# A change to a kernel

A Trainium2 kernel in raw Bass for eight cores. Each change is traced through the code before it is run; then its result is given, and at the end why.

## The inputs

From the reference program:

~~~python
D_MODEL = 2048
BATCH = 1
SEQ = 512
DEPTH = 1
MIX_WIDTH = D_MODEL
GLA_HEADS = 4
GLA_DV = MIX_WIDTH // 2 // GLA_HEADS
GLA_DK = GLA_DV // 2
GLA_RANK = 16
GLA_TAU = 16.0
GLA_CHUNK = 64
ATT_HEADS = 16
ATT_HD = (MIX_WIDTH - GLA_HEADS * GLA_DV) // ATT_HEADS
DILATED_PATTERNS = ((128, 1), (512, 4), (2048, 16))
PEER_NKEYS = 128
PEER_EXPERTS = PEER_NKEYS * PEER_NKEYS
PEER_HEADS = 8
PEER_TOPK = 16
PEER_DQ = 256
PEER_TOKEN_BLOCK = 64
EPS = 1e-6
NEG = -1e30
GLA_QK = GLA_HEADS * GLA_DK
GLA_V = GLA_HEADS * GLA_DV
ATT_W = ATT_HEADS * ATT_HD
IN_SPLITS = (GLA_QK, GLA_QK, GLA_V, GLA_V, GLA_RANK, GLA_RANK, ATT_W, ATT_W, ATT_W)
IN_WIDTH = sum(IN_SPLITS)
kernel_name = "hymba_gla_dilated_peer_encoder"
_drawn_inputs = setup_inputs
def setup_inputs(seed: int = 0) -> dict:
    key = jax.random.key(seed)
    ks = jax.random.split(key, 20)
    nrm = lambda k, shape, scale: jax.random.normal(k, shape, jnp.float32) * scale
    L = DEPTH
    return {
        "x": nrm(ks[0], (BATCH, SEQ, D_MODEL), 1.0),
        "norm1_g": 1.0 + nrm(ks[1], (L, D_MODEL), 0.02),
        "w_in": nrm(ks[2], (L, D_MODEL, IN_WIDTH), D_MODEL ** -0.5),
        "gla_gate_up_f": nrm(ks[3], (L, GLA_RANK, GLA_QK), GLA_RANK ** -0.5),
        "gla_gate_bias_f": nrm(ks[4], (L, GLA_QK), 0.1),
        "gla_gate_up_b": nrm(ks[5], (L, GLA_RANK, GLA_QK), GLA_RANK ** -0.5),
        "gla_gate_bias_b": nrm(ks[6], (L, GLA_QK), 0.1),
        "gla_norm_g": 1.0 + nrm(ks[7], (L, GLA_DV), 0.02),
        "att_norm_g": 1.0 + nrm(ks[8], (L, ATT_W), 0.02),
        "w_out": nrm(ks[9], (L, MIX_WIDTH, D_MODEL), MIX_WIDTH ** -0.5),
        "norm2_g": 1.0 + nrm(ks[10], (L, D_MODEL), 0.02),
        "peer_w_q": nrm(ks[11], (L, D_MODEL, PEER_HEADS * PEER_DQ), D_MODEL ** -0.5),
        "peer_sub_keys": nrm(ks[12], (L, PEER_HEADS, 2, PEER_NKEYS, PEER_DQ // 2), (PEER_DQ // 2) ** -0.5),
        "peer_u": nrm(ks[13], (L, PEER_EXPERTS, D_MODEL), D_MODEL ** -0.5),
        "peer_v": nrm(ks[14], (L, PEER_EXPERTS, D_MODEL), 0.5),
        "final_norm_g": 1.0 + nrm(ks[15], (D_MODEL,), 0.02),
    }
def setup_inputs(seed=0):
    import zlib
    import numpy as np
    out = dict(_drawn_inputs(seed))
    spreads = {}
    factors = {}
    for name, (base, spread) in spreads.items():
        noise = np.random.default_rng([zlib.crc32(name.encode()), seed]).standard_normal(out[name].shape)
        drawn = base * np.exp(spread * noise) if base else spread * noise
        out[name] = __import__('jax').numpy.asarray(drawn.astype(out[name].dtype))
    for name, factor in factors.items():
        out[name] = (out[name] * factor).astype(out[name].dtype)
    return out
~~~

## The kernel

This version passes the check below. Parts that the changes do not touch are left out, as marked.

~~~python
from contextlib import ExitStack
import concourse.bass as bass
import numpy as np
from concourse import mybir
F32 = mybir.dt.float32
F32R = mybir.dt.float32r
U32 = mybir.dt.uint32
ALU = mybir.AluOpType
ACT = mybir.ActivationFunctionType
AX = mybir.AxisListType
CORES = 8
P = 128
# ... lines 13 to 17 left out
D = 2048
KD = D // P
HEADS, DK, DV, RANK = 4, 128, 256, 16
DVT = DV // P
ATT_HEADS, HD = 16, 64
PAIRS = ATT_HEADS // 2
# ... lines 24 to 29 left out
BLOCK = 512
QUARTER = 4
XT = KD // QUARTER
LAST = QUARTER - 1
# ... lines 34 to 38 left out
def places(name):
    return tuple(m for m, n in enumerate(ORDER) if n == name)
M_AV, M_GV = (places("av0"), places("av1")), (places("gv0"), places("gv1"))
M_GATE, M_GK, M_AK, M_AB, M_XT = places("gate")[0], places("gk"), places("ak"), places("ab"), places("xt")
M_GQ, M_GR0, M_GR1, M_AQ0, M_AQ1 = OWN_JOBS = (places("gq"), places("gr0"), places("gr1"), places("aq0"), places("aq1"))
OWN_BANKS = (4, 5, 4, 5, 4)
HEAD_BANKS = (3, 0, 1, 2)
M_OG, M_OA, M_Q = places("og"), places("oa"), places("q")[0]
H_END = M_OA[-1]
SPLIT = sorted([M_GATE, *M_GK, *M_AK, *M_AB, *M_XT, *M_AV[0], *M_AV[1]])
# ... lines 49 to 60 stand in the diff
H_BANKS, ATT_BANKS = (0, 1), (2, 3)
N2_BANKS = (6, 7, 0, 1)
GATHERS = [("u", r) for r in range(TOPK)]
for _r in range(ROUNDS - TOPK):
    GATHERS += [("v", _r), ("u", _r + TOPK)]
GATHERS += [("v", _r) for _r in range(ROUNDS - TOPK, ROUNDS)]
C_IDN, C_FOLD = 0, P
C_N1 = 2 * P
C_N2, C_ATT, C_GLA = C_N1 + KD, C_N1 + 2 * KD, C_N1 + 2 * KD + PAIRS
C_SLOPE = C_GLA + DVT
C_EARLIER, C_LATER = C_SLOPE + PAIRS, C_SLOPE + PAIRS + TT
# ... lines 72 to 81 left out
HALF_VALUES = AT * BLOCK
VALUES = HALF_VALUES + 2 * TT * HEADS * OWN
def bank_of(m):
    if m >= M_Q:
        return 2 + (m - M_Q) // 4 % 2
    for job, bank in zip(OWN_JOBS, OWN_BANKS):
        if m in job:
            return bank
    for job, bank in zip(M_GV, (5, 4)):
        if m in job:
            return bank
    if m in M_GK:
        return HEAD_BANKS[M_GK.index(m)]
    if m in M_AK:
        return (3, 2, 4, 4)[M_AK.index(m)]
    return 4
def turn_of(m):
    return LOADS.index(("w", m))
def turn_of_features(i):
    return LOADS.index(("x", i))
FIRST_HALF = KD + D // 2
# ... lines 103 to 138 left out
class Chain:
    def __init__(self, eng, sem):
        self.eng, self.sem, self.n = eng, sem, 0
    def __call__(self, ins):
        self.after(self.mark(ins))
    def mark(self, ins):
        self.n += 1
        ins.then_inc(self.sem, 1)
        return self.n
    def after(self, n):
        self.eng.wait_ge(self.sem, n)
def layer(nc, x_first, x_t, x_tok, x_own, weights, gate_w, peer_u, peer_v, sub_keys, table, gate_up, gate_mask, gate_add, scan_mask, dist, count,
          gain_f, out):
    with ExitStack() as ctx:
        def sb(name, shape, dt=F32):
            return ctx.enter_context(nc.sbuf_tensor(name, shape, dt))
        def sem(name):
            return ctx.enter_context(nc.semaphore(name))
        psum = ctx.enter_context(nc.psum_tensor("psum", [P, 8, T], F32))
        ring = sb("ring", [P, RING, D])
# ... lines 159 to 161 left out
        with nc.sbuf_tensor("w_parts", [P, MORE, D], F32R) as w_parts:
            pass
        ring_more = sb("ring_more", [P, MORE, D])
# ... lines 165 to 173 left out
        y_gla, y_att, y_gained = sb("y_gla", [P, PAIRS, OWN]), own_x[:, 0:PAIRS], own_x[:, PAIRS:KD]
# ... lines 175 to 203 left out
        x_first_t = work[:, 3072:3072 + KD + D]
# ... lines 205 to 221 left out
        x_out, gain_f_t, gain_row = work[:, 0:1024], work[:, 1024:2048], work[0:1, 3072:5120]
# ... lines 223 to 237 left out
        experts = tk(8)[:, 0:ROUNDS].bitcast(U32)
        gates, dots, weight, gelu = [tk(8)[:, 64 * n:64 * n + 64] for n in (1, 2, 3)] + [tk(9)[:, 0:64]]
        top_exp = tk(9)[:, 64:64 + ROUNDS]
        count_up = const[:, C_COUNT:C_COUNT + TOPK]
        small = tk(9)[:, 192:208]
        ss, r2, tk_neg, tk_sum, tk_inv = small[:, 0:2], small[:, 4:5], small[:, 5:6], small[:, 6:7], small[:, 7:8]
        ss_f, r_f, unused_root = small[:, 8:10], small[:, 12:13], small[:, 13:14]
        s_raw = [sem(f"s_raw{n}") for n in range(SLOTS)]
        s_gather = [sem(f"s_gather{n}") for n in range(FIRST_ONCE)]
        s_first_x, s_first_w = [[sem(f"{name}{i}") for i in range(2)] for name in ("s_first_x", "s_first_w")]
        s_first_hi, s_first_lo = sem("s_first_hi"), sem("s_first_lo")
        s_w_hi, s_w_lo, s_tile_done = sem("s_w_hi"), sem("s_w_lo"), sem("s_tile_done")
        s_table, s_gate_tables, s_att_tables, s_late_tables = [sem(n) for n in (
            "s_table", "s_gate_tables", "s_att_tables", "s_late_tables")]
        s_ones, s_act_hi, s_act_lo, s_own_x = sem("s_ones"), sem("s_act_hi"), sem("s_act_lo"), sem("s_own_x")
        s_x_square, s_x_added, s_r_sums, s_inverse, s_rms, s_r_twice = [sem(n) for n in (
            "s_x_square", "s_x_added", "s_r_sums", "s_inverse", "s_rms", "s_r_twice")]
        s_vector_step, s_scalar_step, s_pool_step = sem("s_vector_step"), sem("s_scalar_step"), sem("s_pool_step")
        s_rows_taken, s_turned, s_gq, s_gr, s_silu, s_aq_zero, s_aq = [sem(n) for n in (
            "s_rows_taken", "s_turned", "s_gq", "s_gr", "s_silu", "s_aq_zero", "s_aq")]
        s_gate_taken, s_ext, s_z, s_gate_log, s_la, s_cum, s_decay = [sem(n) for n in (
            "s_gate_taken", "s_ext", "s_z", "s_gate_log", "s_la", "s_cum", "s_decay")]
        s_v_rows, s_decayed, s_scores, s_at_copied, s_at_masked = [sem(n) for n in (
            "s_v_rows", "s_decayed", "s_scores", "s_at_copied", "s_at_masked")]
        s_weighed, s_mix, s_mix_hi, s_mix_lo, s_half_mixed, s_mixed = [sem(n) for n in (
            "s_weighed", "s_mix", "s_mix_hi", "s_mix_lo", "s_half_mixed", "s_mixed")]
        s_head_square, s_head_inverse, s_head_rms, s_gla_y = [sem(n) for n in (
            "s_head_square", "s_head_inverse", "s_head_rms", "s_gla_y")]
        s_ak_taken, s_logits, s_biased, s_max, s_probs, s_probs_turned, s_counted, s_prob_sum = [sem(n) for n in (
            "s_ak_taken", "s_logits", "s_biased", "s_max", "s_probs", "s_probs_turned", "s_counted", "s_prob_sum")]
        s_values, s_y_gained, s_y_att = sem("s_values"), sem("s_y_gained"), sem("s_y_att")
        s_att_square, s_att_sum, s_att_inverse, s_att_rms, s_att_out = [sem(n) for n in (
            "s_att_square", "s_att_sum", "s_att_inverse", "s_att_rms", "s_att_out")]
        s_residual, s_h_part, s_h_rows, s_h_turned, s_h_summed, s_h_gain, s_h_square, s_square_folded, s_n2_turned = [sem(n) for n in (
            "s_residual", "s_h_part", "s_h_rows", "s_h_turned", "s_h_summed", "s_h_gain", "s_h_square", "s_square_folded", "s_n2_turned")]
        s_n2_inverse, s_n2_rms, s_n2, s_q_rows, s_q_turned, s_q_t, s_key_scores, s_key_taken = [sem(n) for n in (
            "s_n2_inverse", "s_n2_rms", "s_n2", "s_q_rows", "s_q_turned", "s_q_t", "s_key_scores", "s_key_taken")]
# ... lines 275 to 282 stand in the diff
        def gathered(eng, g):
            n = FIRST_GATHER + g
            eng.wait_ge(s_gather[place_of(n)], 16 * uses(n))
        def buffer(n):
            p = place_of(n)
            if p >= FIRST_PART:
                part = (*PARTS, *ONCE_PARTS)[p - FIRST_PART]
                return late[:, D * part:D * (part + 1)]
            return ring[:, p] if p < RING else ring_more[:, FREED[p - RING]]
        def features(i):
            return x_first_t[:, KD:KD + D] if i == 0 else buffer(turn_of_features(i))
        def gains_of(k):
            return x_first_t[:, k:k + 1]
        def place_free(eng, n):
# ... lines 297 to 300 left out
            elif last < FIRST_GATHER:
# ... lines 302 to 307 left out
                elif m in SPLIT:
                    eng.wait_ge(s_w_lo, SPLIT.index(m))
                else:
                    eng.wait_ge(s_tile_done, m + 1)
            else:
                what, r = GATHERS[last - FIRST_GATHER]
                eng.wait_ge(s_dot if what == "u" else s_v_round, r + 1)
        @block.sync
        def _(sp):
            for i in range(2):
                c, w = slice(FIRST_HALF * i, FIRST_HALF + D // 2 * i), slice(D // 2 * i, D // 2 * (i + 1))
                sp.dma_start(x_first_t[:, c], x_first[:, c]).then_inc(s_first_x[i], 16)
                sp.dma_start(buffer(0)[:, w], weights[0, :, w]).then_inc(s_first_w[i], 16)
            for n in range(1, FIRST_GATHER):
                place_free(sp, n)
                what, m = LOADS[n]
                if what == "x":
                    src = x_t[m - 1]
                elif m in M_XT:
                    src = x_tok[M_XT.index(m)]
                else:
                    src = gate_w if m == M_GATE else weights[m - sum(t < m for t in (M_GATE, *M_XT))]
# ... lines 330 to 338 stand in the diff
            link = Chain(pool, s_pool_step)
            pool.wait_ge(s_act_lo, QUARTER)
            pool.wait_ge(s_x_square, 2)
            pool.dma_start(up, gate_up).then_inc(s_gate_tables, 16)
            pool.dma_start(gmask, gate_mask).then_inc(s_gate_tables, 16)
            pool.dma_start(gadd, gate_add).then_inc(s_gate_tables, 16)
            pool.dma_start(scan_t, scan_mask).then_inc(s_gate_tables, 16)
# ... lines 346 to 348 left out
                pool.wait_ge(s_at_copied, 2 * (h + 1))
                for b in range(2):
                    for d in range(2):
                        nc.gpsimd.affine_select(out=at[:, b, d], in_=at[:, b, d], compare_op=ALU.is_ge, fill=0.0, base=-1 if b > d else 0,
                                                pattern=[[1 - 2 * d, OWN]], channel_multiplier=2 * d - 1).then_inc(s_at_masked, 1)
            pool.wait_ge(s_mix_lo, HEADS)
            pool.dma_start(dist_t, dist).then_inc(s_att_tables, 16)
# ... lines 356 to 368 stand in the diff
            for g, (what, r) in enumerate(GATHERS):
                n = FIRST_GATHER + g
                pool.wait_ge(s_experts, r // EIGHT + 1)
                place_free(pool, n)
                pool.indirect_dma_start(buffer(n), None, peer_u if what == "u" else peer_v,
                                        bass.IndirectOffsetOnAxis(experts[:, r:r + 1], 0)).then_inc(s_gather[place_of(n)], 16)
        @block.scalar
        def _(eng):
            link = Chain(eng, s_scalar_step)
            def split(m):
                n, w = turn_of(m), SPLIT.index(m)
# ... lines 380 to 383 left out
            def root(dst, inverted, count_of, done):
                eng.wait_ge(inverted, count_of)
                nc.scalar.activation(dst, dst, ACT.Sqrt).then_inc(done, 1)
# ... lines 387 to 394 left out
            def value_rows(b):
                eng.wait_ge(s_rms, 1)
                eng.wait_ge(s_tile_done, M_AV[b][-1] + 1)
                for s in range(AT):
                    nc.scalar.activation(vbuf[:, HALF_VALUES * b + BLOCK * s:HALF_VALUES * b + BLOCK * (s + 1)], psum[:, s], ACT.Copy, scale=r_tok[:, s:s + 1]).then_inc(s_v_rows, 1)
            def gate_logs(h):
# ... lines 401 to 405 left out
                link(nc.scalar.activation(la, la, ACT.Exp, scale=-1.0))
                nc.scalar.activation(la, la, ACT.Ln, bias=1.0).then_inc(s_gate_log, 1)
            def gate_exps(h):
# ... lines 409 to 413 left out
                for d in range(2):
                    block = in_time(decay[:, n, T * d:T * d + P])
                    link.mark(nc.scalar.activation(grow[:, d], block, ACT.Exp, bias=mid[:, n, 0, d:d + 1], scale=-1.0 / TAU))
                    last = link.mark(nc.scalar.activation(q_local[:, d], in_time(decay[:, n, T * d:T * d + P])[:, 0], ACT.Exp, bias=mid[:, n, 1, d:d + 1], scale=1.0 / TAU))
                link.after(last)
                nc.scalar.activation(decay[:, n], decay[:, n], ACT.Exp, scale=1.0 / TAU).then_inc(s_decay, 1)
            def copy_at(h):
# ... lines 421 to 425 left out
                for b in range(2):
                    nc.scalar.activation(at[:, b], psum[0:OWN, HEAD_BANKS[h], HALF * b:HALF * b + P].rearrange("p (d q) -> p d q", q=OWN),
                                         ACT.Copy, scale=r_twice[0:OWN, 2 * b:2 * b + 1]).then_inc(s_at_copied, 1)
# ... lines 429 to 436 left out
            def head_rows(b):
                root(g_r[:, b:b + 1], s_head_inverse, b + 1, s_head_rms)
                eng.wait_ge(s_head_rms, b + 1)
                nc.scalar.activation(rows[:, 0:256], psum[:, bank_of(M_GV[b][0]), 0:DV], ACT.Copy, scale=g_r[:, b:b + 1]).then_inc(s_rows_taken, 1)
# ... lines 441 to 443 left out
            def top_exps(b):
                eng.wait_ge(s_top, b + 1)
                nc.scalar.activation(top_exp[:, TOPK * b:TOPK * (b + 1)], top, ACT.Exp, bias=tk_neg, scale=r2, accum_out=tk_sum).then_inc(s_top_exp, 1)
            def squares(i):
                if i:
                    eng.wait_ge(s_x_added, i)
                nc.scalar.activation(sq, features(i), ACT.Square).then_inc(s_x_square, 1)
            def features_hi(k):
                nc.scalar.activation(act_hi[:, k], features(k // QUARTER)[:, BLOCK * (k % QUARTER):BLOCK * (k % QUARTER + 1)],
                                     ACT.Copy, scale=gains_of(k)).then_inc(s_act_hi, 1)
            eng.wait_ge(s_ones, 1)
            nc.scalar.activation(a_r, ones[:, 0:1], ACT.Copy)
            for n in range(2):
                eng.wait_ge(s_first_x[n], 16)
                for i in (2 * n, 2 * n + 1):
                    features_hi(i)
                eng.wait_ge(s_first_w[n], 16)
                for i in (2 * n, 2 * n + 1):
# ... lines 462 to 474 stand in the diff
            value_rows(0)
            gate_logs(0)
            split(M_GK[1])
            gate_exps(0)
            gate_logs(1)
            take_rows(0)
            split(M_GK[2])
# ... lines 482 to 511 left out
            split(M_AK[0])
            value_rows(1)
            split(M_AK[1])
# ... lines 515 to 517 left out
            split(M_AK[2])
            exps(1)
            split(M_AK[3])
# ... lines 521 to 523 left out
            for i in range(1, QUARTER):
                split(M_AB[i])
            for a in range(ALONE, PAIRS):
                exps(a)
            root(a_r, s_att_inverse, 1, s_att_rms)
            for i in range(2):
                eng.wait_ge(s_h_rows, i + 1)
                if i:
# ... lines 532 to 539 stand in the diff
                        eng.wait_ge(s_q_turned, b) if b else eng.wait_ge(s_turned, len(OWN_JOBS) + 2)
                        nc.scalar.copy(rows[:, :], psum[:, bank_of(M_Q + 4 * b)]).then_inc(s_q_rows, 1)
                        if 1 <= b < 3:
                            top_exps(b - 1)
                    if m == TURN_Q[b]:
                        eng.wait_ge(s_q_turned, b + 1)
                        if b:
# ... lines 547 to 552 stand in the diff
                            nc.scalar.activation(n2[:, BLOCK * j:BLOCK * (j + 1)], psum[:, N2_BANKS[j]], ACT.Copy, scale=r2).then_inc(s_n2, 1)
            for b in range(HEAD_BLOCKS):
                if b < 2:
                    top_exps(2 + b)
                c = slice(TOPK * b, TOPK * (b + 1))
                eng.wait_ge(s_dot, TOPK * (b + 1))
                nc.scalar.activation(gelu[:, c], dots[:, c], ACT.Gelu).then_inc(s_gelu, 1)
            for i in range(2):
                eng.wait_ge(s_gain_spread, i + 1)
                nc.scalar.copy(gain_f_t[:, BLOCK * i:BLOCK * (i + 1)], psum[:, 2 + i]).then_inc(s_gain_rows, 1)
            eng.wait_ge(s_n2_rms, 1)
            nc.scalar.activation(unused_root, r2, ACT.Sqrt)
            for i in range(2):
                eng.wait_ge(s_v_round, ROUNDS + i)
                if i:
# ... lines 568 to 573 stand in the diff
                return [w[:, SPLIT.index(m) % 2].rearrange("p (k c) -> p k c", c=columns) for w in (w_hi, w_lo)]
            def column_tile(m):
                hi, lo = parts(m, P)
                o = psum[:, bank_of(m)]
                if m == M_GATE:
                    for k in range(KD):
                        between(m, k)
# ... lines 581 to 592 left out
            def four_columns_tile(m, q):
                hi, lo = parts(m, BLOCK)
                for i in range(QUARTER):
                    between(m, i)
                    k = QUARTER * q + i
                    for j in (3, 0, 1, 2):
                        o, c = psum[:, AB_BANKS[j], 0:SEEN], slice(P * j, P * (j + 1))
                        if k == 0:
                            pe.wait_ge((s_biased, s_counted, s_y_att, s_ak_taken)[j], ALONE)
# ... lines 602 to 605 left out
            def row_tile(m, q):
                hi, lo = parts(m, BLOCK)
# ... lines 608 to 620 left out
            def mixed_tile(m):
                hi, lo = parts(m, BLOCK)
                j = M_XT.index(m)
                for f in range(QUARTER):
# ... lines 625 to 627 left out
                    o, c = psum[:, 6 + f // 2, 256 * (f % 2):256 * (f % 2 + 1)], slice(P * f, P * (f + 1))
# ... lines 629 to 635 left out
            def own_tile(m, first, last_part, features, bank, tokens):
                landed(pe, turn_of(m))
                tile_in = buffer(turn_of(m)).rearrange("p (k c) -> p k c", c=BLOCK)
# ... lines 639 to 643 left out
            def head_values(m, b, q):
                landed(pe, turn_of(m))
                tile_in = buffer(turn_of(m)).rearrange("p (k c) -> p k c", c=BLOCK)
                for i in range(QUARTER):
                    for e in range(2):
                        c = 256 * i + OWN * (2 * b + e)
                        last = nc.tensor.matmul(psum[OWN * e:OWN * (e + 1), bank_of(m), 0:DV], mixed(q)[:, c:c + OWN],
                                                tile_in[:, i, DV * e:DV * (e + 1)], start=(q == 0 and i == 0), stop=(q == LAST and i == LAST))
                last.then_inc(s_tile_done, 1)
            def out_tile(m, y, banks, first, closed):
                landed(pe, turn_of(m))
                tile_in = buffer(turn_of(m))
                for i in range(2):
                    for e in range(2):
                        c = 2 * e + i
                        last = nc.tensor.matmul(psum[OWN * e:OWN * (e + 1), banks[i]], y, tile_in[:, BLOCK * c:BLOCK * (c + 1)],
# ... lines 660 to 667 left out
            def before(m):
# ... lines 669 to 676 left out
                elif m == M_GR1[0]:
                    pe.wait_ge(s_gq, 1)
                elif m == M_AQ0[0]:
# ... lines 680 to 693 left out
                elif m == M_AK[1]:
                    pe.wait_ge(s_v_rows, 2 * AT)
                elif m == M_AK[2]:
                    pe.wait_ge(s_gla_y, 2)
                elif m == M_AK[3]:
# ... lines 699 to 702 left out
                    pe.wait_ge(s_gla_y, 2)
                elif m in M_OA:
                    if m == M_OA[0]:
                        pe.wait_ge(s_ak_taken, 2)
                    pe.wait_ge(s_y_gained, M_OA.index(m) + 1)
                elif M_Q <= m < M_Q + QUARTER:
                    pe.wait_ge(s_h_gain, m - M_Q + 1)
                elif m > M_Q + 4 and (m - M_Q) % 4 == 0:
                    pe.wait_ge(s_q_rows, (m - M_Q) // 4 - 1)
            def between(m, k):
                if m == LAST and k == LAST:
                    sum_squares()
                elif m == M_GK[0] and k == 6:
                    z(0)
                elif m == M_GK[1] and k == 3:
                    turn(0)
                elif m == M_GK[1] and k == 13:
                    z(2)
                elif m == M_GK[1] and k == 14:
                    scores(0)
                elif m == M_GK[2] and k == 5:
# ... lines 724 to 728 left out
                elif m == M_GK[3] and k == 9:
                    turn(1)
                elif m == M_AV[1][0] and k == 1:
                    turn(2)
                elif m == M_XT[2] and k == 2:
                    turn(3)
                elif m == M_AV[1][1] and k == 1:
# ... lines 736 to 754 stand in the diff
                elif m == M_OG[2]:
                    pair_a(3)
                elif m == M_OA[2]:
                    pair_b(3)
                elif m == M_OG[3]:
                    pair_c(3)
                elif m == M_OA[3]:
# ... lines 762 to 787 left out
            def tile(m):
                if m in SPLIT[1:]:
                    pe.wait_ge(s_w_lo, SPLIT.index(m))
                before(m)
                if m == M_GATE or m in M_GK or m in M_AK:
                    column_tile(m)
                elif m in M_AB:
                    four_columns_tile(m, M_AB.index(m))
                elif m in M_XT:
                    mixed_tile(m)
                elif m in M_OG:
                    k = M_OG.index(m)
                    out_tile(m, y_gla[:, k], H_BANKS, k == 0, k == PAIRS - 1)
                elif m in M_OA:
                    a = M_OA.index(m)
                    out_tile(m, y_gained[:, a], ATT_BANKS, a == 0, a == PAIRS - 1)
                elif m >= M_Q:
                    q = (m - M_Q) % 4
                    own_tile(m, q == 0, q == LAST, K_ORDER[q], bank_of(m), lambda k: h_gain[:, k])
                else:
                    for job in M_AV:
                        if m in job:
                            row_tile(m, job.index(m))
                    for b, job in enumerate(M_GV):
                        if m in job:
                            head_values(m, b, job.index(m))
                    for job, bank in zip(OWN_JOBS, OWN_BANKS):
                        if m in job:
                            q = job.index(m)
                            own_tile(m, q == 0, q == LAST, q, bank, lambda k: own_x[:, k])
# ... lines 818 to 832 left out
            def z(h):
# ... lines 834 to 836 left out
                c = slice(DK * h, DK * (h + 1))
# ... lines 838 to 856 left out
            def pair_b(a):
                pe.wait_ge(s_probs, a + 1)
                if a == ALONE:
                    pe.wait_ge(s_ak_taken, ALONE + 2)
# ... lines 861 to 865 left out
            def pair_c(a):
                pe.wait_ge(s_counted, a + 1)
                if a == ALONE:
                    pe.wait_ge(s_ak_taken, ALONE + 3)
                if a:
                    pe.wait_ge(s_y_att, a)
                else:
                    pe.wait_ge(s_v_rows, 2 * AT)
                    pe.wait_ge(s_gla_y, 1)
                def probs(s, e):
                    return prob_t[a % 2][:, P * s + OWN * e:P * s + OWN * (e + 1)]
                halves = [slice(HD * e, HD * (e + 1)) for e in range(2)]
# ... lines 878 to 885 stand in the diff
                    for s in range(AT):
                        for e, half in enumerate(halves):
                            last = nc.tensor.matmul(psum[half, 5, OWN:2 * OWN], ones[:, 0:HD], probs(s, e), start=(s == 0), stop=(s == AT - 1))
                last.then_inc(s_values, 1)
            def turn_h(i):
                pe.wait_ge(s_h_rows, i + 1)
                for f in range(4):
                    c = BLOCK * i + P * f
                    last = nc.tensor.matmul(psum[:, 6 + i, P * f:P * (f + 1)], h_rows[:, c:c + P], idn, start=True, stop=True)
                last.then_inc(s_h_turned, 1)
            def sum_h(i):
                pe.wait_ge(s_n2, 3 + i)
                nc.tensor.matmul(psum[:, H_BANKS[i]], idn, h_rows[:, BLOCK * i:BLOCK * (i + 1)], start=True, stop=False).then_inc(s_h_summed, 1)
# ... lines 899 to 904 left out
            def across_halves(sums, done):
                for i in range(2):
                    last = nc.tensor.matmul(psum[:, 4, BLOCK - 1:BLOCK], fold, sums[:, i:i + 1], start=(i == 0), stop=(i == 1))
                last.then_inc(done, 1)
            def keep_busy(n):
                for _ in range(n):
                    nc.tensor.matmul(psum[:, 7, 0:P], ones[:, :], ones[:, :], start=True, stop=True)
            pe.wait_ge(s_ones, 1)
            keep_busy(WARM_UP)
# ... lines 914 to 928 stand in the diff
                        pe.wait_ge(s_q_t, b + 1)
                        pe.wait_ge(s_late_tables, 16)
                        if b:
                            pe.wait_ge(s_key_taken, b)
                        for e in range(2):
                            for c in range(2):
                                to = 256 * (b % 2) + NKEYS * c
                                last = nc.tensor.matmul(psum[OWN * e:OWN * (e + 1), 5, to:to + NKEYS],
# ... lines 937 to 942 stand in the diff
                if m == KEY_Q[1]:
                    for i in range(2):
                        sum_h(i)
            pe.wait_ge(s_gain_f, 16)
            pe.wait_ge(s_q_rows, HEAD_BLOCKS)
            for i in range(2):
                for e in range(2):
                    c = 2 * e + i
                    last = nc.tensor.matmul(psum[OWN * e:OWN * (e + 1), 2 + i], ones[0:1, 0:OWN], gain_row[:, BLOCK * c:BLOCK * (c + 1)], start=True, stop=True)
                last.then_inc(s_gain_spread, 1)
            for g, (what, r) in enumerate(GATHERS):
# ... lines 954 to 960 left out
                for i in range(2):
                    for e in range(2):
                        c = 2 * e + i
                        last = nc.tensor.matmul(psum[OWN * e:OWN * (e + 1), H_BANKS[i]], spread[:, b % 2, k], v_rows[:, BLOCK * c:BLOCK * (c + 1)],
                                                start=False, stop=(r == ROUNDS - 1))
                    if i or r == ROUNDS - 1:
                        last.then_inc(s_v_round, 1)
            pe.wait_ge(s_x2_square, 2)
            across_halves(ss_f, s_x2_folded)
        @block.vector
        def _(dve):
            link = Chain(dve, s_vector_step)
            def rest(m):
                w = SPLIT.index(m)
                dve.wait_ge(s_w_hi, w)
                if m == M_GATE:
# ... lines 977 to 982 left out
            def inverse(ms, width, dst, done):
                link(nc.vector.tensor_scalar(dst, ms, 1.0 / width, EPS, ALU.mult, ALU.add))
                nc.vector.reciprocal(dst, dst).then_inc(done, 1)
# ... lines 986 to 988 left out
            def decays(h):
# ... lines 990 to 1002 left out
                for c, near in enumerate((NEAR_1, NEAR_2)):
# ... lines 1004 to 1041 left out
            def mix_low(h):
                dve.wait_ge(s_mix_hi, h + 1)
                c = slice(OWN * h, OWN * (h + 1))
                nc.vector.tensor_tensor(mix_lo[:, :, c], mix, mix_hi[:, :, c].bitcast(F32), ALU.subtract).then_inc(s_mix_lo, 1)
            def own_queries(b):
                dve.wait_ge(s_turned, 4 + b)
                for e in range(2):
                    r = slice(HD * e, HD * (e + 1))
# ... lines 1050 to 1053 left out
            def add_squares(i):
                dve.wait_ge(s_x_square, i + 1)
                link(nc.vector.tensor_tensor(sq[:, 0:2 * T], sq[:, 0:2 * T], sq[:, 2 * T:4 * T], ALU.add))
                if i:
                    link(nc.vector.tensor_tensor(sq_sum, sq_sum, sq[:, 0:T], ALU.add))
                    last = nc.vector.tensor_tensor(sq_sum, sq_sum, sq[:, T:2 * T], ALU.add)
                else:
                    last = nc.vector.tensor_tensor(sq_sum, sq[:, 0:T], sq[:, T:2 * T], ALU.add)
                last.then_inc(s_x_added, 1)
                dve.wait_ge(s_x_added, i + 1)
            def features_lo(k):
                dve.wait_ge(s_act_hi, k + 1)
                nc.vector.scalar_tensor_tensor(
                    out=act_lo[:, k], in0=features(k // QUARTER)[:, BLOCK * (k % QUARTER):BLOCK * (k % QUARTER + 1)],
                    scalar=gains_of(k), in1=act_hi[:, k].bitcast(F32), op0=ALU.mult, op1=ALU.subtract).then_inc(s_act_lo, 1)
            for n in range(2):
                dve.wait_ge(s_first_x[n], 16)
                for i in (2 * n, 2 * n + 1):
                    features_lo(i)
                dve.wait_ge(s_first_w[n], 16)
                for i in (2 * n, 2 * n + 1):
# ... lines 1075 to 1086 stand in the diff
                found = []
                for values, cut, best, where in searches:
                    apart()
                    found.append(link.mark(nc.vector.max(best[:, 0:EIGHT], values)))
                for (values, cut, best, where), n in zip(searches, found):
                    link.after(n)
                    apart()
# ... lines 1094 to 1109 left out
            def expert_ids(b, c):
                c8, n = slice(EIGHT * c, EIGHT * (c + 1)), EIGHT * (c + 1)
# ... lines 1112 to 1121 left out
            def route(b):
                dve.wait_ge(s_key_scores, b + 1)
                c16 = slice(TOPK * b, TOPK * (b + 1))
# ... lines 1125 to 1129 left out
                few = pair_cut[:, 0:EIGHT * EIGHT]
                link(nc.vector.tensor_tensor(few.rearrange("p (a b) -> p a b", b=EIGHT), val[:, 0, 0:EIGHT].unsqueeze(2).broadcast_to([P, EIGHT, EIGHT]),
                                             val[:, 1, 0:EIGHT].unsqueeze(1).broadcast_to([P, EIGHT, EIGHT]), ALU.add))
                if b:
                    dve.wait_ge(s_top_exp, b)
                apart()
                link(nc.vector.max(top[:, 0:EIGHT], few))
# ... lines 1137 to 1142 stand in the diff
                                             val[:, 1].unsqueeze(1).broadcast_to([P, TOPK, TOPK]), ALU.add))
                apart()
                link(nc.vector.match_replace(pair_cut, top[:, 0:EIGHT], pair_sum, LOW))
                apart()
                link(nc.vector.max(top[:, EIGHT:TOPK], pair_cut))
                apart()
                link(nc.vector.max_index(place[:, EIGHT:TOPK], top[:, EIGHT:TOPK], pair_cut))
                expert_ids(b, 1)
                if b == 0:
                    dve.wait_ge(s_n2_rms, 1)
                nc.vector.tensor_scalar(tk_neg, top[:, 0:1], -1.0, r2, ALU.mult, ALU.mult).then_inc(s_top, 1)
# ... lines 1154 to 1165 left out
            def mixed_rows(j):
                for i in range(2):
                    dve.wait_ge(s_tile_done, M_XT[j] + 1) if i else dve.wait_ge(s_half_mixed, j + 1)
                    k = QUARTER * j + 2 * i
                    nc.vector.tensor_tensor(mixed(j)[:, BLOCK * i:BLOCK * (i + 1)].rearrange("p (k q) -> p k q", k=2),
                                            psum[:, 6 + i].rearrange("p (k q) -> p k q", k=2),
                                            across(const[:, C_N1 + k:C_N1 + k + 2], 256), ALU.mult).then_inc(s_mixed, 1)
            def head_inverse(b):
                dve.wait_ge(s_head_square, b + 1)
                inverse(g_r[:, b:b + 1], DV, g_r[:, b:b + 1], s_head_inverse)
# ... lines 1176 to 1184 left out
            def take_keys(a):
                if a < ALONE:
                    dve.wait_ge(s_tile_done, M_AK[a] + 1)
                    bank = bank_of(M_AK[a])
                else:
                    dve.wait_ge(s_tile_done, M_AB[-1] + 1)
                    bank = AB_BANKS[a - ALONE]
                if 2 <= a < ALONE + 2:
# ... lines 1193 to 1204 left out
            def count_probs(a):
                dve.wait_ge(s_probs_turned, a + 1)
                if a >= 2:
                    dve.wait_ge(s_values, a - 1)
# ... lines 1209 to 1211 left out
            def values(a):
                dve.wait_ge(s_values, a + 1)
# ... lines 1214 to 1222 left out
                else:
                    link(nc.vector.tensor_tensor(pair_sq, y_att[:, a], y_att[:, a], ALU.mult))
                    last = nc.vector.tensor_tensor(att_sq, att_sq, pair_sq, ALU.add)
                    link(last) if a < PAIRS - 1 else last.then_inc(s_att_square, 1)
            rest(M_GATE)
            dve.wait_ge(s_r_sums, 1)
            link.mark(nc.vector.tensor_scalar(r_bc, psum[:, 5], 1.0 / D, EPS, ALU.mult, ALU.add))
            link(nc.vector.tensor_scalar(r_tok, psum[:, 6, 0:TT], 1.0 / D, EPS, ALU.mult, ALU.add))
# ... lines 1231 to 1238 left out
            dve.wait_ge(s_tile_done, M_GATE + 1)
            dve.wait_ge(s_gate_tables, 64)
            nc.vector.tensor_tensor(in_time(ext), stored(psum[:, bank_of(M_GATE)]), stored(r_bc), ALU.mult).then_inc(s_gate_taken, 1)
# ... lines 1242 to 1291 left out
            rest(M_AK[0])
            gla_out(0)
            rest(M_AK[1])
# ... lines 1295 to 1299 left out
            rest(M_AK[2])
# ... lines 1301 to 1303 left out
            rest(M_AK[3])
# ... lines 1305 to 1318 left out
            for a in range(ALONE, PAIRS):
# ... lines 1320 to 1334 left out
            for i in range(2):
                part = x_res[:, BLOCK * i:BLOCK * (i + 1)]
                nc.vector.tensor_tensor(part, psum[:, H_BANKS[i]], part, ALU.add).then_inc(s_h_part, 1)
            dve.wait_ge(s_att_sum, 1)
            inverse(psum[:, 5, P:P + 1], ATT_HEADS * HD, a_r, s_att_inverse)
            dve.wait_ge(s_att_rms, 1)
            dve.wait_ge(s_h_part, 2)
            for i in range(2):
                dve.wait_ge(s_tile_done, H_END + 1) if i else dve.wait_ge(s_att_out, 1)
                c = slice(BLOCK * i, BLOCK * (i + 1))
                nc.vector.scalar_tensor_tensor(out=h_rows[:, c], in0=psum[:, ATT_BANKS[i]], scalar=a_r, in1=x_res[:, c],
                                               op0=ALU.mult, op1=ALU.add).then_inc(s_h_rows, 1)
# ... lines 1347 to 1354 stand in the diff
            for b in range(HEAD_BLOCKS):
                if b == 1:
                    route(3)
                for g, (what, r) in enumerate(GATHERS):
                    if what == "u" and r // TOPK == b:
                        if r == EARLY_DOTS:
                            route(2)
                        gathered(dve, g)
                        row = buffer(FIRST_GATHER + g)
                        nc.vector.scalar_tensor_tensor(out=row, in0=row, scalar=1.0, in1=n2, op0=ALU.mult, op1=ALU.mult,
                                                       accum_out=dots[:, r:r + 1]).then_inc(s_dot, 1)
                c16 = slice(TOPK * b, TOPK * (b + 1))
                dve.wait_ge(s_gelu, b + 1)
                dve.wait_ge(s_gates, b + 1)
                link(nc.vector.tensor_tensor(weight[:, c16], gelu[:, c16], gates[:, c16], ALU.mult))
                if b >= 2:
# ... lines 1371 to 1384 stand in the diff
def quarter_tiles(w):
    n = w.shape[1] // BLOCK
    return w.reshape(4, QUARTER, P, n, BLOCK).transpose(3, 0, 2, 1, 4).reshape(n, 4, P, D)
def weight_tiles(a):
    w_in = a["w_in"][0]
    qk, vg, att = HEADS * DK, HEADS * DV, ATT_HEADS * HD
    at = np.cumsum([0, qk, qk, vg, vg, RANK, RANK, att, att, att])
    gq, gk, gv, gr, gf, gb, aq, ak, av = [w_in[:, at[n]:at[n + 1]] for n in range(9)]
    tiles = np.empty((NTILES, P, D), np.float32)
    tiles[list(M_GK)] = column_tiles(gk)
    tiles[list(M_AK)] = column_tiles(ak[:, :BLOCK])
    tiles[list(M_AB)] = quarter_tiles(ak[:, BLOCK:])[0]
# ... lines 1397 to 1400 left out
    tiles[[*M_OG, *M_OA]] = a["w_out"][0].reshape(KD, P, D)
    tiles[M_Q:] = quarter_tiles(a["peer_w_q"][0])[:, list(K_ORDER)].reshape(16, P, D)
    return np.ascontiguousarray(tiles[[m for m in range(NTILES) if m not in M_XT and m != M_GATE]])
def core_tables(core, a):
# ... lines 1405 to 1408 left out
    before = start - 2 * np.arange(1, pairs_before + 1)
# ... lines 1410 to 1418 left out
    earlier, after = local < start, local >= start + BLOCK_TOKENS
# ... lines 1420 to 1426 left out
    gate, up = np.zeros((D, P), np.float32), np.zeros((P, HEADS * DK), np.float32)
# ... lines 1428 to 1455 left out
def layout(a):
    x = a["x"][0]
    col = lambda v: v.reshape(-1, P).T
    slopes = (2.0 ** (-8.0 * np.arange(1, ATT_HEADS + 1) / ATT_HEADS)).astype(np.float32).reshape(PAIRS, 2)
    eye = np.eye(P, dtype=np.float32)
    half = np.eye(OWN, dtype=np.float32)
    shared = {
        "weights": weight_tiles(a), "peer_u": a["peer_u"][0], "peer_v": a["peer_v"][0],
        "sub_keys": np.ascontiguousarray(a["peer_sub_keys"][0].reshape(2 * PEER_HEADS, NKEYS, P).transpose(2, 0, 1).reshape(P, 2 * PEER_HEADS * NKEYS)),
        "gain_f": a["final_norm_g"].reshape(1, D)}
    cores = []
    for c in range(CORES):
        order, earlier, later, back, own = core_tables(c, a)
# ... lines 1469 to 1472 left out
        cores.append({
            **shared, **own, "table": np.ascontiguousarray(table), "x_own": np.concatenate([x[order[:OWN], :D // 2], x[order[:OWN], D // 2:]]),
            "x_first": np.ascontiguousarray(np.concatenate([col(a["norm1_g"][0]), tiles[0]], axis=1)), "x_t": np.ascontiguousarray(tiles[1:]),
            "x_tok": np.ascontiguousarray(x[order].reshape(TT, P, XT, BLOCK).transpose(2, 1, 0, 3).reshape(XT, P, TT * BLOCK))})
# ... lines 1477 to 1479 left out
def kernel(**inputs):
# ... lines 1481 to 1485 left out
    out = nc.dram_tensor("out", (P, D // 2), F32, kind="ExternalOutput").ap()
    layer(nc, *args, out)
    r = run_bass_kernel_spmd(nc, cores, core_ids=list(range(CORES)))
    rows = np.empty((T, D), np.float32)
    for c in range(CORES):
        own = BLOCK_TOKENS * (c // 2) + c % 2 + 2 * np.arange(OWN)
        rows[own[::-1] if c % 2 else own] = r.results[c]["out"].reshape(2, OWN, D // 2).transpose(1, 0, 2).reshape(OWN, D)
    return rows.reshape(1, T, D)
~~~

## The check

Each version is built for the chip and then run in the instruction-level simulator with its race detector on. The run must end, and the outputs must be finite and agree with the reference within bounds. A version can fail by a data race, a semaphore race, a deadlock, NaN or inf, wrong values, a read of memory that it has not written, or a refusal by the build. The simulator fills memory that was never written with NaN and refuses most reads of bytes that still belong to an earlier tile. The race detector takes semaphore waits and drains, with what follows from them, as order. Queue order serves between TensorE's matmuls and transposes, except in the row-tile case below; on another engine it does not order a compute instruction's write after an earlier compute instruction's read, whatever the distance. It also counts as data races, when nothing orders them, two engines on one PSUM bank and 32-partition quadrant, reads included; two matmuls from different row tiles of one tiling mode into one bank and quadrant; and two Pool instructions in which different Q7 cores both read or both write the same 16 partitions, the cores being counted from each operand's start partition. A wait on an engine's compute instruction covers its earlier compute instructions. Most reads of SBUF or PSUM bytes last written under another tensor's name are refused, padding included.

## Change 1, to the kernel above

~~~diff
--- before.py
+++ after.py
@@ -49,12 +49,13 @@
 LOADS = ([("w", 0)] + [(what, i) for i in range(1, XT) for what in ("w", "x")]
          + [("w", m) for m in range(XT, NTILES)])
 ALONE = len(M_AK)
+POOL_SUMS = (0, 3, 5, 6)
 AB_BANKS = (6, 7, 5, 4)
 HEAD_BLOCKS = PEER_HEADS // 2
 K_ORDER = (0, 2, 1, 3)
 TURN_Q = (M_Q + LAST,) + tuple(min(M_Q + 4 * b + 4, NTILES - 1) for b in range(1, HEAD_BLOCKS))
 KEY_Q = (M_Q + LAST,) + tuple(min(M_Q + 4 * b + 5, NTILES - 1) for b in range(1, HEAD_BLOCKS))
-WARM_UP = 26
+WARM_UP = 2
 EARLY_DOTS = 4
 EIGHT = TOPK // 2
 ROUNDS = HEAD_BLOCKS * TOPK
@@ -275,8 +276,8 @@
         s_apart, s_top, s_top_exp, s_experts, s_gates = [sem(n) for n in (
             "s_apart", "s_top", "s_top_exp", "s_experts", "s_gates")]
         s_dot, s_gelu, s_spread, s_v_round = [sem(n) for n in ("s_dot", "s_gelu", "s_spread", "s_v_round")]
-        s_x2_square, s_x2_folded, s_f_inverse, s_f_rms, s_final, s_gain_f, s_gain_spread, s_gain_rows, s_out = [sem(n) for n in (
-            "s_x2_square", "s_x2_folded", "s_f_inverse", "s_f_rms", "s_final", "s_gain_f", "s_gain_spread", "s_gain_rows", "s_out")]
+        s_x2_square, s_x2_folded, s_f_inverse, s_f_rms, s_final, s_final_2, s_gained, s_gain_f, s_gain_spread, s_gain_rows, s_out = [sem(n) for n in (
+            "s_x2_square", "s_x2_folded", "s_f_inverse", "s_f_rms", "s_final", "s_final_2", "s_gained", "s_gain_f", "s_gain_spread", "s_gain_rows", "s_out")]
         block = ctx.enter_context(nc.Block())
         def landed(eng, n):
             eng.wait_ge(s_raw[place_of(n)], 16 * uses(n))
@@ -330,9 +331,8 @@
                 sp.dma_start(buffer(n), src).then_inc(s_raw[place_of(n)], 16)
             sp.wait_ge(s_tile_done, NTILES)
             sp.dma_start(gain_row, gain_f).then_inc(s_gain_f, 16)
-            for i in range(2):
-                sp.wait_ge(s_final, i + 1)
-                sp.dma_start(out[:, BLOCK * i:BLOCK * (i + 1)], x_out[:, BLOCK * i:BLOCK * (i + 1)]).then_inc(s_out, 16)
+            sp.wait_ge(s_final, 1)
+            sp.dma_start(out[:, 0:BLOCK], x_out[:, 0:BLOCK]).then_inc(s_out, 16)
             sp.wait_ge(s_out, 32)
         @block.gpsimd
         def _(pool):
@@ -356,13 +356,13 @@
             pool.dma_start(work[:, 2560:2560 + AT * OWN], count).then_inc(s_att_tables, 16)
             pool.wait_ge(s_tile_done, M_GV[1][-1] + 1)
             pool.dma_start(x_res, x_own).then_inc(s_residual, 16)
-            for a in range(PAIRS - 1):
-                if a == ALONE:
+            for n, a in enumerate(POOL_SUMS):
+                if n == 2:
                     pool.wait_ge(s_tile_done, M_AB[2] + 1)
                     pool.dma_start(late[:, 4096:6144], sub_keys).then_inc(s_late_tables, 16)
                 pool.wait_ge(s_counted, a + 1)
-                if a:
-                    pool.wait_ge(s_values, a)
+                if n:
+                    pool.wait_ge(s_values, POOL_SUMS[n - 1] + 1)
                 p = prob_t[a % 2]
                 link(nc.gpsimd.tensor_tensor(prob_sum, p[:, 0:P], p[:, P:2 * P], ALU.add))
                 nc.gpsimd.tensor_tensor(prob_sum, prob_sum, p[:, 2 * P:3 * P], ALU.add).then_inc(s_prob_sum, 1)
@@ -462,13 +462,13 @@
                     c = slice(BLOCK * i, BLOCK * (i + 1))
                     nc.scalar.copy(w_hi[:, 0, c], buffer(0)[:, c]).then_inc(s_first_hi, 1)
             eng.dma_start(const[:, :], table).then_inc(s_table, 16)
-            squares(0)
             for i in range(1, XT):
                 split(i)
                 landed(eng, turn_of_features(i))
                 for k in range(QUARTER * i, QUARTER * (i + 1)):
                     features_hi(k)
-                squares(i)
+                squares(i - 1)
+            squares(LAST)
             split(M_GATE)
             root(r_all[:, :], s_inverse, 1, s_rms)
             split(M_GK[0])
@@ -532,8 +532,6 @@
                     eng.wait_ge(s_h_square, i)
                 nc.scalar.activation(junk, h_rows[:, BLOCK * i:BLOCK * (i + 1)], ACT.Square, accum_out=ss[:, i:i + 1]).then_inc(s_h_square, 1)
             for m in range(M_Q, NTILES):
-                if m == M_Q + 1:
-                    root(r2, s_n2_inverse, 1, s_n2_rms)
                 for b in range(HEAD_BLOCKS):
                     if m == M_Q + 4 * b + LAST:
                         eng.wait_ge(s_tile_done, m + 1)
@@ -547,6 +545,7 @@
                             eng.wait_ge(s_key_scores, b)
                         nc.scalar.copy(q_t, psum[:, 4, 0:256]).then_inc(s_q_t, 1)
                     if m == KEY_Q[b] and b == 0:
+                        root(r2, s_n2_inverse, 1, s_n2_rms)
                         eng.wait_ge(s_n2_rms, 1)
                         for j in range(4):
                             eng.wait_ge(s_n2_turned, j + 1)
@@ -568,6 +567,11 @@
                     eng.wait_ge(s_x2_square, i)
                 nc.scalar.activation(junk, psum[:, H_BANKS[i]], ACT.Square, accum_out=ss_f[:, i:i + 1]).then_inc(s_x2_square, 1)
             root(r_f, s_f_inverse, 1, s_f_rms)
+            eng.wait_ge(s_f_rms, 1)
+            eng.wait_ge(s_gained, 2)
+            nc.scalar.activation(x_out[:, BLOCK:2 * BLOCK], x_out[:, BLOCK:2 * BLOCK], ACT.Copy, scale=r_f).then_inc(s_final_2, 1)
+            eng.wait_ge(s_final_2, 1)
+            eng.dma_start(out[:, BLOCK:2 * BLOCK], x_out[:, BLOCK:2 * BLOCK]).then_inc(s_out, 16)
         @block.tensor
         def _(pe):
             def parts(m, columns):
@@ -736,19 +740,19 @@
                     turn(4)
                 elif m == M_AV[1][3] and k == 2:
                     turn_heads(0)
-                elif m == M_AK[1] and k == 5:
+                elif m == M_AK[1] and k == 7:
                     turn_heads(1)
                 for a in range(ALONE - 1):
                     if m == M_AK[a + 1] and k == 2 and a:
                         pair_a(a)
-                    if m == M_AK[a + 1] and k == (7 if a else 3):
+                    if m == M_AK[a + 1] and k == (7 if a else 5):
                         pair_b(a)
-                    if m == M_AK[a + 1] and k == (14 if a else 10):
+                    if m == M_AK[a + 1] and k == (14 if a else 12):
                         pair_c(a)
             def after(m):
                 if m == M_GQ[1]:
                     z(1)
-                elif m == M_AQ0[1]:
+                elif m == M_GR1[3]:
                     scores(3)
                 elif m == M_GV[1][2]:
                     pair_a(0)
@@ -878,8 +882,8 @@
                 for s in range(AT):
                     for e, half in enumerate(halves):
                         nc.tensor.matmul(psum[half, 5, 0:OWN], av[:, a // 4, s, a % 4, half], probs(s, e), start=(s == 0), stop=(s == AT - 1))
-                if a < PAIRS - 1:
-                    pe.wait_ge(s_prob_sum, a + 1)
+                if a in POOL_SUMS:
+                    pe.wait_ge(s_prob_sum, POOL_SUMS.index(a) + 1)
                     for e, half in enumerate(halves):
                         last = nc.tensor.matmul(psum[half, 5, OWN:2 * OWN], ones[:, 0:HD], prob_sum[:, OWN * e:OWN * (e + 1)], start=True, stop=True)
                 else:
@@ -914,15 +918,12 @@
             for m in range(NTILES):
                 tile(m)
                 after(m)
-                if m == M_Q + 1:
-                    pe.wait_ge(s_h_square, 2)
-                    across_halves(ss, s_square_folded)
                 for b in range(HEAD_BLOCKS):
                     if m == TURN_Q[b]:
                         pe.wait_ge(s_q_rows, b + 1)
                         if b:
                             pe.wait_ge(s_q_t, b)
-                        else:
+                        if b == 1:
                             pe.wait_ge(s_n2_inverse, 1)
                         folded(psum[:, 4]).then_inc(s_q_turned, 1)
                     if m == KEY_Q[b]:
@@ -937,6 +938,9 @@
                                                         q_t[:, OWN * (2 * e + c):OWN * (2 * e + c + 1)], keys[:, 2 * (2 * b + e) + c],
                                                         start=True, stop=True)
                         last.then_inc(s_key_scores, 1)
+                        if b == 0:
+                            pe.wait_ge(s_h_square, 2)
+                            across_halves(ss, s_square_folded)
                 if m == KEY_Q[0] + 1:
                     for j in range(4):
                         turn_n2(j)
@@ -1075,12 +1079,12 @@
                     dve.wait_ge(s_first_hi, i + 1)
                     c = slice(BLOCK * i, BLOCK * (i + 1))
                     nc.vector.tensor_tensor(w_lo[:, 0, c], buffer(0)[:, c], w_hi[:, 0, c].bitcast(F32), ALU.subtract).then_inc(s_first_lo, 1)
-            add_squares(0)
             for i in range(1, XT):
                 rest(i)
                 for k in range(QUARTER * i, QUARTER * (i + 1)):
                     features_lo(k)
-                add_squares(i)
+                add_squares(i - 1)
+            add_squares(LAST)
             def apart():
                 dve.sem_inc(s_apart, 1)
             def best_eight(searches):
@@ -1137,6 +1141,9 @@
                 apart()
                 link(nc.vector.max_index(place[:, 0:EIGHT], top[:, 0:EIGHT], few))
                 expert_ids(b, 0)
+                if b == 0:
+                    dve.wait_ge(s_square_folded, 1)
+                    inverse(psum[:, 4, BLOCK - 1:BLOCK], D, r2, s_n2_inverse)
                 next_eight(searches)
                 link.mark(nc.vector.tensor_copy(idx_f[:, :, EIGHT:TOPK], idx[:, :, EIGHT:TOPK]))
                 link(nc.vector.tensor_tensor(pair_sum.rearrange("p (a b) -> p a b", b=TOPK), val[:, 0].unsqueeze(2).broadcast_to([P, TOPK, TOPK]),
@@ -1347,8 +1354,6 @@
             for i in range(2):
                 for e in range(2):
                     gained_h(i, e)
-            dve.wait_ge(s_square_folded, 1)
-            inverse(psum[:, 4, BLOCK - 1:BLOCK], D, r2, s_n2_inverse)
             for b in range(2):
                 route(b)
             dve.wait_ge(s_n2, 4)
@@ -1371,14 +1376,16 @@
                     dve.wait_ge(s_v_round, TOPK * (b - 1))
                 nc.vector.tensor_tensor(spread[:, b % 2], fold[:, 0:OWN].unsqueeze(1).broadcast_to([P, TOPK, OWN]),
                                         across(weight[:, c16], OWN), ALU.mult).then_inc(s_spread, 1)
+            dve.wait_ge(s_gain_rows, 2)
+            for i in range(2):
+                c = slice(BLOCK * i, BLOCK * (i + 1))
+                dve.wait_ge(s_v_round, ROUNDS + i)
+                nc.vector.tensor_tensor(x_out[:, c], psum[:, H_BANKS[i]], gain_f_t[:, c], ALU.mult).then_inc(s_gained, 1)
             dve.wait_ge(s_x2_folded, 1)
             inverse(psum[:, 4, BLOCK - 1:BLOCK], D, r_f, s_f_inverse)
             dve.wait_ge(s_f_rms, 1)
-            dve.wait_ge(s_gain_rows, 2)
-            for i in range(2):
-                c = slice(BLOCK * i, BLOCK * (i + 1))
-                nc.vector.scalar_tensor_tensor(out=x_out[:, c], in0=psum[:, H_BANKS[i]], scalar=r_f, in1=gain_f_t[:, c],
-                                               op0=ALU.mult, op1=ALU.mult).then_inc(s_final, 1)
+            dve.wait_ge(s_gained, 1)
+            nc.vector.tensor_scalar(x_out[:, 0:BLOCK], x_out[:, 0:BLOCK], r_f, None, ALU.mult).then_inc(s_final, 1)
 def column_tiles(w):
     n = w.shape[1] // P
     return w.reshape(KD, P, n, P).transpose(2, 1, 0, 3).reshape(n, P, D)
~~~

### Trace

1. Hunks in diff order.
 - Constants: adds `POOL_SUMS = (0, 3, 5, 6)`; `WARM_UP` goes from 26 to 2 (bank 7 dummy matmuls).
 - Semaphores: adds `s_final_2` and `s_gained`.
 - SP: stores only `out[:, 0:BLOCK]`, after `s_final` 1; still waits for `s_out` 32.
 - Pool: sums probabilities for four pairs only; touches `prob_sum`, `s_prob_sum` and the place of the `sub_keys` DMA.
 - ACT, DVE: `squares(i)` and `add_squares(i)` run one turn later.
 - ACT: `root(r2, ...)` moves from `M_Q + 1` to `KEY_Q[0]`.
 - ACT end: scales the second half of `x_out` and issues its store.
 - PE: `turn_heads(1)`, `pair_b(0)`, `pair_c(0)` move to k = 7, 5, 12; `scores(3)` moves to after `M_GR1[3]`.
 - PE: `pair_c` chooses its branch by `POOL_SUMS`; `across_halves(ss, ...)` moves behind the first key scores (bank 4, column 511).
 - DVE: `inverse(... r2 ...)` moves into `route(0)`; the tail multiplies `psum[:, H_BANKS[i]]` by the gain early, into `x_out`.

2. `WARM_UP`, semaphores. The dummy matmuls read `ones` after `s_ones` and nothing reads their sums, so for the check two serve as well as 26. Two more semaphores are a small growth; the full count depends on lines left out.

3. Pool sums. Trips: n=0 a=0 waits `s_counted` 1; n=1 a=3 waits `s_counted` 4 and `s_values` 1; n=2 a=5 waits `s_counted` 6 and `s_values` 4; n=3 a=6 waits `s_counted` 7 and `s_values` 6. PE in `pair_c(a)` waits `s_prob_sum` 1, 2, 3, 4 for a = 0, 3, 5, 6, which matches. Can `prob_sum` be overwritten while PE reads it? `pool.wait_ge(s_values, POOL_SUMS[n - 1] + 1)` covers the matmuls that read it.
 Can DVE overwrite `prob_t[a % 2]` under Pool's read? `count_probs(a)` waits `s_values` a - 1, meaning pair a-2 is finished, and PE finished that pair only after Pool's sum where a sum existed.

4. Pool deadlock. The `M_AB[2]` wait now stands before a=5. AB column groups wait `ALONE` (4) of `s_y_att` and others, so pair 3 must close first; its sum is n=1, ahead of the AB wait. No cycle. Pairs 1, 2, 4 and 7 take the direct branch, `ones[:, 0:HD]` against `probs(s, e)` accumulated over s after the value group has stopped; the two halves sit in different quadrants, so each `start` clears only its own.

5. Squares. ACT at i=1 runs `features_hi(4..7)` then `squares(0)`; at i=2 `squares(1)` waits `s_x_added` 1; after the loop `squares(3)` waits 3. DVE at i=1 runs `features_lo(4..7)` then `add_squares(0)`, which waits `s_x_square` 1; it ends with `add_squares(3)`, which waits 4. Each wait is met by work already issued on the other side. Pool's `s_x_square` 2 now implies more finished work than before, not less. The `place_free` lines for feature tiles are left out; a count of `s_x_square` is reached later, never earlier, relative to the feature reads.

6. `r2` path. PE at `M_Q + 3`: waits `s_q_rows` 1, folds into bank 4, waits `s_q_t` 1, writes key scores to bank 5, waits `s_h_square` 2, then writes bank 4 column 511. Is ACT still reading bank 4? `s_q_t` 1 closes that: the q_t copy is done.
 DVE `route(0)` waits `s_key_scores` 1, later `s_square_folded` 1, then `inverse`. ACT has given `s_q_t` before it blocks in `root` on `s_n2_inverse`, and DVE blocks on `s_n2_rms` only at the end of `route(0)`. No cycle. The next fold into bank 4 is b=1, guarded by `if b == 1: pe.wait_ge(s_n2_inverse, 1)`. The removed early b=0 wait matters only to the removed early column 511.

7. PE placement. `pair_b(0)` at 5, `turn_heads(1)` at 7 and `pair_c(0)` at 12 keep their order. `scores(3)` moves to after `M_GR1[3]`; `ORDER`, `scores` and the DVE steps for head 3 are left out, so its new place cannot be closed by printed lines and carries no weight here.

8. Tail, DVE side. `dve.wait_ge(s_gain_rows, 2)`, then for i=0 `dve.wait_ge(s_v_round, ROUNDS + i)` and a `tensor_tensor` with in0 `psum[:, H_BANKS[i]]`. `s_v_round` counts 63 after rounds 0 to 62, 64 after i=0 of the last round, 65 after i=1. So DVE reads bank 0 after 64 and bank 1 after 65. One PSUM input and one SBUF input is legal.

9. Tail, ACT side. It also runs `eng.wait_ge(s_v_round, ROUNDS + i)`, then `nc.scalar.activation(junk, psum[:, H_BANKS[i]], ACT.Square, ...)`, so it reads bank 0 after 64 and bank 1 after 65.
 Does anything order the two reads of bank 0? ACT's waits there are `s_n2_rms`, `s_v_round` and, for i=1, its own `s_x2_square`; `s_gained` is waited only after `root(r_f, ...)`. DVE's waits before its products are `s_gain_rows` 2, which precedes the squares on ACT, and `s_v_round`; no `s_x2_square`.
 In the old code DVE read these banks after `s_x2_folded` and `s_f_rms`, both of which follow ACT's squares. Those waits now stand behind the products.

10. What that means. Both accesses cover all 128 partitions of bank 0, then of bank 1. The Trainium skill's PSUM page says ScalarE and VectorE on one bank and quadrant at once collide even when both only read, and the race detector counts that pair. Finding: an unordered bank access on every schedule.

11. Remaining tail. DVE's scale of the first half waits `s_f_rms` and `s_gained` 1; ACT's waits `s_gained` 2 and its own `s_f_rms`. ACT's store follows `s_final_2`; SP's follows `s_final`. `s_out` 32 is the sum of both full DMA increments, so no partial count can satisfy it. Bank 4 column 511 for `ss_f` is a separate bank.

12. Weighing. Pool sums, the delayed squares and the `r2` move close on printed waits; `scores(3)` stays undecided. The tail fault is plain: ACT's Square and DVE's gain multiply both read `psum[:, H_BANKS[i]]` released by the same `s_v_round` count, with nothing between them. The forecast is a data race reported as a PSUM bank conflict between ScalarE and VectorE.

Verdict before the run: it fails with a data race (chance of passing: 4 in 100).

### Result

The version failed with a data race.

~~~text
PsumBankConflict: PSUM bank conflict (core 0): Activation READ(psum) and the earlier DVE READ(psum) both use PSUM bank 0, partitions 0-31, and nothing orders them: the earlier instruction is DVE instruction #511 and engine Activation is only synchronized with DVE instructions through #510.
Prior Instruction I-4532 : DVE TensorTensor wait:S[s_v_round]>=64 out=[dt.float32@work_set:[[6656, 128], [1, 512]]] in=[dt.float32@psum_set:[[4096, 128], [1, 512]], dt.float32@work_set+1024:[[6656, 128], [1, 512]]] op=AluOpType.mult  update:S[s_gained]++1
Current Instruction I-1252 : ACT Activation wait:S[s_v_round]>=64 out=[dt.float32@work_set+5504:[[6656, 128], [1, 512]], dt.float32@vbuf_set+3528:[[3584, 128], [1, 1]]] in=[dt.float32@psum_set:[[4096, 128], [1, 512]], 0, 1, 0] func=ActivationFunctionType.Square  update:S[s_x2_square]++1
~~~

## Trying a fix

Step 9 found it: ACT's Square I-1252 and DVE's product I-4532 both read PSUM bank 0 after `s_v_round` 64; ACT knows DVE only through #510, not #511. Bank 1 has the same gap at 65. DVE must wait for `s_x2_square` i + 1, which leaves ACT's square and the fold first.

~~~diff
--- before.py
+++ after.py
@@ -1380,5 +1380,5 @@
             for i in range(2):
                 c = slice(BLOCK * i, BLOCK * (i + 1))
-                dve.wait_ge(s_v_round, ROUNDS + i)
+                dve.wait_ge(s_x2_square, i + 1)
                 nc.vector.tensor_tensor(x_out[:, c], psum[:, H_BANKS[i]], gain_f_t[:, c], ALU.mult).then_inc(s_gained, 1)
             dve.wait_ge(s_x2_folded, 1)
~~~

Each product now follows ACT's square of its own bank, and that square follows `s_v_round` 64 or 65, so PE's last write stays ordered too. While DVE reads bank 0, ACT may read only bank 1. No cycle arises: the squares wait for no `s_gained`, and `root(r_f, ...)` needs only the fold and DVE's inverse. What remains is a second tail fault over `work[:, 0:1024]`, whose earlier users are partly left out. Chance of passing: 93 in 100.

The patched version passed the check.

The run confirms that ordering each product after ACT's square of its bank clears the race and shows no second fault; the patched version was not run on a chip. The patch cures the fault and gives up the overlap of square and product on one bank. "DVE must wait" is too strong: ACT's squares could wait for `s_gained` i + 1. "the fold first" is false: product 1 and the fold both follow `s_x2_square` 2, unordered.

## Why change 1 failed

The deciding rule, in the check and in the Trainium skill's PSUM page, is that two engines on one bank and quadrant conflict, reads included. Before the change, `s_x2_folded` and `s_f_rms` kept DVE's reads behind ACT's squares. That page measured ScalarE and VectorE reads together raising the error and mostly returning wrong data, so on a chip the output could be wrong whenever the reads overlap.

The trace in hindsight. The forecast was right. Steps 8 to 10 decided it, and they hold. The recounted sums hold too: `s_values` waits of 1, 4 and 6 in step 3, and 63, 64 and 65 in step 8. Step 5 did not look at `sum_squares`, whose body is left out, and left the `place_free` lines open; step 7 left `scores(3)` open. The patched version keeps the move of `scores(3)`, the later squares and `sum_squares` at its old place, and it passed, so together they raise no fault in the simulator. The trace named no second fault, and the run showed none.

To carry over. When a PSUM read is moved ahead of the waits it used to follow, list every other engine that still reads or writes that bank and quadrant and find the wait that orders the two, because there two reads conflict as well.
